# Swap of the key up-projection evacuation and the rope-key head copies between the scalar and vector engines, with the GpSimd filler schedule moved up one step

A Trainium2 kernel in raw Bass, reviewed for correctness before it was run.

## The reference

~~~python
import math
import jax, jax.numpy as jnp
from jax import lax
import numpy as np
D_MODEL = 1024
BATCH = 1
SEQ = 512
DEPTH = 1
CHUNK = 64
Q_BLOCK = 128
EPS = 1e-6
NEG_INF = -1e30
MLA_HEADS = 8
MLA_Q_RANK = 384
MLA_KV_RANK = 256
MLA_NOPE_DIM = 64
MLA_ROPE_DIM = 32
MLA_V_DIM = 64
ROPE_BASE = 10000.0
SWA_Q_HEADS = 16
SWA_KV_HEADS = 2
SWA_GROUP = SWA_Q_HEADS // SWA_KV_HEADS
SWA_HEAD_DIM = 64
SWA_WINDOW = 128
SWA_WINDOW_CHUNKS = SWA_WINDOW // CHUNK
REL_BUCKETS = 32
REL_MAX_DIST = 128
D_FF = 2816
N_BRANCHES = 2
IN_SIZES = (MLA_Q_RANK, MLA_KV_RANK, MLA_ROPE_DIM,
            SWA_Q_HEADS * SWA_HEAD_DIM, SWA_KV_HEADS * SWA_HEAD_DIM, SWA_KV_HEADS * SWA_HEAD_DIM)
D_IN = sum(IN_SIZES)
IN_SPLIT_POINTS = tuple(int(s) for s in np.cumsum(IN_SIZES)[:-1])
MLA_OUT = MLA_HEADS * MLA_V_DIM
SWA_OUT = SWA_Q_HEADS * SWA_HEAD_DIM
kernel_name = "chunk_causal_hybrid_mla_swa_block"
def rms_norm(x, g):
    xf = x.astype(jnp.float32)
    y = xf * lax.rsqrt(jnp.mean(xf * xf, axis=-1, keepdims=True) + EPS)
    return (y * g.astype(jnp.float32)).astype(x.dtype)
def swiglu(x, w1, w3, w2):
    return (jax.nn.silu(x @ w1) * (x @ w3)) @ w2
def rope_tables(seq_len):
    inv_freq = ROPE_BASE ** (-jnp.arange(0, MLA_ROPE_DIM, 2, dtype=jnp.float32) / MLA_ROPE_DIM)
    ang = jnp.arange(seq_len, dtype=jnp.float32)[:, None] * inv_freq[None, :]
    return jnp.cos(ang), jnp.sin(ang)
def apply_rope(x, cos, sin):
    xf = x.astype(jnp.float32)
    x1, x2 = jnp.split(xf, 2, axis=-1)
    out = jnp.concatenate([x1 * cos - x2 * sin, x2 * cos + x1 * sin], axis=-1)
    return out.astype(x.dtype)
def t5_bucket(n):
    half = REL_BUCKETS // 2
    max_exact = half // 2
    ret = jnp.where(n < 0, half, 0)
    n = jnp.abs(n)
    large = max_exact + (jnp.log(jnp.maximum(n, 1).astype(jnp.float32) / max_exact)
                         / math.log(REL_MAX_DIST / max_exact) * (half - max_exact)).astype(jnp.int32)
    large = jnp.minimum(large, half - 1)
    return ret + jnp.where(n < max_exact, n, large)
def band_rel_bias(rel_table):
    qi = jnp.arange(CHUNK, dtype=jnp.int32)[:, None]
    kk = jnp.arange(SWA_WINDOW_CHUNKS * CHUNK, dtype=jnp.int32)[None, :]
    dist = qi + (SWA_WINDOW_CHUNKS - 1) * CHUNK - kk
    bias = rel_table[t5_bucket(dist)]
    return jnp.transpose(bias, (2, 0, 1)).astype(jnp.float32)
def mla_attention(c_q, c_kv, k_pe, cos, sin, q_norm, w_uq, kv_norm, w_ukv):
    B, S, _ = c_q.shape
    q = (rms_norm(c_q, q_norm) @ w_uq).reshape(B, S, MLA_HEADS, MLA_NOPE_DIM + MLA_ROPE_DIM)
    q_nope, q_pe = q[..., :MLA_NOPE_DIM], q[..., MLA_NOPE_DIM:]
    kv = (rms_norm(c_kv, kv_norm) @ w_ukv).reshape(B, S, MLA_HEADS, MLA_NOPE_DIM + MLA_V_DIM)
    k_nope, v = kv[..., :MLA_NOPE_DIM], kv[..., MLA_NOPE_DIM:]
    q_pe = apply_rope(q_pe, cos[:, None, :], sin[:, None, :])
    k_pe = apply_rope(k_pe, cos, sin)
    scale = (MLA_NOPE_DIM + MLA_ROPE_DIM) ** -0.5
    outs = []
    for i in range(S // Q_BLOCK):
        q0, q1 = i * Q_BLOCK, (i + 1) * Q_BLOCK
        logits = (jnp.einsum('bqhd,bkhd->bhqk', q_nope[:, q0:q1], k_nope[:, :q1])
                  + jnp.einsum('bqhr,bkr->bhqk', q_pe[:, q0:q1], k_pe[:, :q1]))
        logits = logits.astype(jnp.float32) * scale
        q_chunk = jnp.arange(q0, q1) // CHUNK
        k_chunk = jnp.arange(q1) // CHUNK
        mask = k_chunk[None, :] <= q_chunk[:, None]
        logits = jnp.where(mask[None, None], logits, NEG_INF)
        p = jax.nn.softmax(logits, axis=-1).astype(v.dtype)
        outs.append(jnp.einsum('bhqk,bkhd->bqhd', p, v[:, :q1]))
    return jnp.concatenate(outs, axis=1).reshape(B, S, MLA_OUT)
def swa_attention(q, k, v, rel_bias, sinks):
    B, S, _ = q.shape
    n_chunks = S // CHUNK
    W = SWA_WINDOW_CHUNKS
    q = q.reshape(B, n_chunks, CHUNK, SWA_KV_HEADS, SWA_GROUP, SWA_HEAD_DIM)
    def band(t):
        t = t.reshape(B, n_chunks, CHUNK, SWA_KV_HEADS, SWA_HEAD_DIM)
        tp = jnp.pad(t, ((0, 0), (W - 1, 0), (0, 0), (0, 0), (0, 0)))
        return jnp.concatenate([tp[:, j:j + n_chunks] for j in range(W)], axis=2)
    kb, vb = band(k), band(v)
    logits = jnp.einsum('bcqhgd,bckhd->bchgqk', q, kb).astype(jnp.float32) * (SWA_HEAD_DIM ** -0.5)
    logits = logits + rel_bias.reshape(SWA_KV_HEADS, SWA_GROUP, CHUNK, W * CHUNK)
    key_chunk = (jnp.arange(n_chunks)[:, None]
                 + (jnp.arange(W * CHUNK) // CHUNK)[None, :] - (W - 1))
    valid = key_chunk >= 0
    logits = jnp.where(valid[None, :, None, None, None, :], logits, NEG_INF)
    sink = sinks.astype(jnp.float32).reshape(SWA_KV_HEADS, SWA_GROUP)[None, None, :, :, None, None]
    m = jnp.maximum(jnp.max(logits, axis=-1, keepdims=True), sink)
    p = jnp.exp(logits - m)
    denom = jnp.sum(p, axis=-1, keepdims=True) + jnp.exp(sink - m)
    p = (p / denom).astype(vb.dtype)
    o = jnp.einsum('bchgqk,bckhd->bcqhgd', p, vb)
    return o.reshape(B, S, SWA_OUT)
def setup_inputs(seed: int = 0) -> dict:
    key = jax.random.key(seed)
    ks = jax.random.split(key, 24)
    def dense(k, fan_in, fan_out):
        return jax.random.normal(k, (DEPTH, fan_in, fan_out), jnp.float32) * fan_in ** -0.5
    def gain(k, dim):
        return 1.0 + 0.01 * jax.random.normal(k, (DEPTH, dim), jnp.float32)
    return {
        "x": jax.random.normal(ks[0], (BATCH, SEQ, D_MODEL), jnp.float32),
        "ffn1_norm": gain(ks[1], D_MODEL),
        "ffn1_w1": dense(ks[2], D_MODEL, D_FF),
        "ffn1_w3": dense(ks[3], D_MODEL, D_FF),
        "ffn1_w2": dense(ks[4], D_FF, D_MODEL),
        "mix_norm": gain(ks[5], D_MODEL),
        "w_in": dense(ks[6], D_MODEL, D_IN),
        "mla_q_norm": gain(ks[7], MLA_Q_RANK),
        "mla_w_uq": dense(ks[8], MLA_Q_RANK, MLA_HEADS * (MLA_NOPE_DIM + MLA_ROPE_DIM)),
        "mla_kv_norm": gain(ks[9], MLA_KV_RANK),
        "mla_w_ukv": dense(ks[10], MLA_KV_RANK, MLA_HEADS * (MLA_NOPE_DIM + MLA_V_DIM)),
        "rel_table": 0.5 * jax.random.normal(ks[11], (REL_BUCKETS, SWA_Q_HEADS), jnp.float32),
        "swa_sinks": 0.5 * jax.random.normal(ks[12], (DEPTH, SWA_Q_HEADS), jnp.float32),
        "w_gate": dense(ks[13], D_MODEL, N_BRANCHES * D_MODEL),
        "w_o_mla": dense(ks[14], MLA_OUT, D_MODEL),
        "w_o_swa": dense(ks[15], SWA_OUT, D_MODEL),
        "w_out": dense(ks[16], D_MODEL, D_MODEL),
        "ffn2_norm": gain(ks[17], D_MODEL),
        "ffn2_w1": dense(ks[18], D_MODEL, D_FF),
        "ffn2_w3": dense(ks[19], D_MODEL, D_FF),
        "ffn2_w2": dense(ks[20], D_FF, D_MODEL),
        "final_norm": 1.0 + 0.01 * jax.random.normal(ks[21], (D_MODEL,), jnp.float32),
    }
def reference(x, ffn1_norm, ffn1_w1, ffn1_w3, ffn1_w2, mix_norm, w_in, mla_q_norm, mla_w_uq,
              mla_kv_norm, mla_w_ukv, rel_table, swa_sinks, w_gate, w_o_mla, w_o_swa, w_out,
              ffn2_norm, ffn2_w1, ffn2_w3, ffn2_w2, final_norm):
    S = x.shape[1]
    rel_bias = band_rel_bias(rel_table)
    cos, sin = rope_tables(S)
    for l in range(DEPTH):
        x = x + 0.5 * swiglu(rms_norm(x, ffn1_norm[l]), ffn1_w1[l], ffn1_w3[l], ffn1_w2[l])
        h = rms_norm(x, mix_norm[l])
        proj = h @ w_in[l]
        c_q, c_kv, k_pe, q_s, k_s, v_s = jnp.split(proj, IN_SPLIT_POINTS, axis=-1)
        y_mla = mla_attention(c_q, c_kv, k_pe, cos, sin, mla_q_norm[l], mla_w_uq[l],
                              mla_kv_norm[l], mla_w_ukv[l]) @ w_o_mla[l]
        y_swa = swa_attention(q_s, k_s, v_s, rel_bias, swa_sinks[l]) @ w_o_swa[l]
        g_mla, g_swa = jnp.split(jax.nn.sigmoid(h @ w_gate[l]), N_BRANCHES, axis=-1)
        x = x + (g_mla * y_mla + g_swa * y_swa) @ w_out[l]
        x = x + 0.5 * swiglu(rms_norm(x, ffn2_norm[l]), ffn2_w1[l], ffn2_w3[l], ffn2_w2[l])
    return rms_norm(x, final_norm)
_drawn_inputs = setup_inputs
def setup_inputs(seed=0):
    import zlib
    import numpy as np
    out = dict(_drawn_inputs(seed))
    spreads = {}
    factors = {'ffn1_norm': 8.0,
     'mix_norm': 8.0,
     'mla_q_norm': 22.916,
     'mla_kv_norm': 25.453,
     'swa_sinks': 8.0,
     'ffn2_norm': 47.033,
     'final_norm': 30.078,
     'rel_table': 3.924}
    for name, (base, spread) in spreads.items():
        noise = np.random.default_rng([zlib.crc32(name.encode()), seed]).standard_normal(out[name].shape)
        drawn = base * np.exp(spread * noise) if base else spread * noise
        out[name] = __import__('jax').numpy.asarray(drawn.astype(out[name].dtype))
    for name, factor in factors.items():
        out[name] = (out[name] * factor).astype(out[name].dtype)
    return out
~~~

## The kernel before

This version passed the check below.

Parts that the change does not touch are left out, as marked.

~~~python
import concourse.bass as bass
from concourse import mybir
from contextlib import ExitStack
import numpy as np
D, S, FF = 1024, 512, 2816
P = 128
KD = D // P
EPS = 1e-6
CHUNK = 64
NC = S // CHUNK
TT = S // P
NEG = -1e30
QR, KVR, ROPE, NOPE, VD = 384, 256, 32, 64, 64
MH = 8
SH, SKV, SD = 16, 2, 64
SG = SH // SKV
BUCKETS, MAX_DIST = 32, 128
BAND = 2 * CHUNK
NDIST = BAND + CHUNK - 1
PARTS = (8, 8, 6)
UNIT = 8 * P
STAGED, SPLIT = 4, 2
U_KS, U_VS, U_QS, U_LAT, U_KPE, U_UK, U_UV, U_UQ, U_GATE, U_OA, U_OB, U_OUT, U_MIX = (
    0, 1, 2, 10, 15, 16, 17, 18, 21, 37, 41, 49, 57)
G_QS, G_LAT, G_SUM, G_SPREAD, G_KPE, G_UK, G_UV, G_UQ, G_GATE, G_OA, G_OB, G_OUT, G_MIX = (
    2, (10, 11, 12, 14, 16), {"kv": 13, "q": 18}, {"kv": 15, "q": 23}, 17, 19, 24, 28, 36, 52, 60, 68, 76)
FFN_UNITS = 2 * sum(PARTS) + KD * len(PARTS)
MIX_U = MIX_G = FFN_UNITS
FFN2_U, FFN2_G = MIX_U + U_MIX, MIX_G + G_MIX
UNITS = FFN2_U + FFN_UNITS
W_STEPS, M_STEPS = NC * 2, MH * TT
STEPS = W_STEPS + M_STEPS
# ... lines 33 to 56 left out
def groups_by(u):
# ... lines 58 to 66 left out
    elif w < U_UQ:
        g = {U_KPE: G_KPE + 1, U_UK: G_UK + 4, U_UV: G_UV + 4}[w]
    elif w < U_GATE:
        g = G_UQ + (8 * (w - U_UQ) + 7) // 3 + 1
# ... lines 71 to 83 left out
def trunk_layer(nc, x_t, gains, ffn1_w1, ffn1_w3, ffn1_w2, ffn2_w1, ffn2_w3, ffn2_w2, w_in, w_kpe, w_uk,
# ... lines 85 to 87 left out
    ALU, ACT, AX = mybir.AluOpType, mybir.ActivationFunctionType, mybir.AxisListType
    bias_rows = nc.dram_tensor("bias_rows", [SH, CHUNK, NDIST], f32)
    with ExitStack() as ctx:
        def sb(name, shape, dt=f32, scope=ctx):
            return scope.enter_context(nc.sbuf_tensor(name, shape, dt))
        def sem(name):
            return ctx.enter_context(nc.semaphore(name))
# ... lines 95 to 113 left out
        with ExitStack() as ffn:
            h_hi = sb("h_hi", [P, max(PARTS), S], f32r, ffn)
            h_lo = sb("h_lo", [P, max(PARTS), S], f32r, ffn)
            a_rms = sb("a_rms", [P, 2, S], f32, ffn)
            silu = sb("silu", [P, 2, S], f32, ffn)
# ... lines 119 to 130 left out
        with ExitStack() as r:
            om = sb("om", [P, 2, MH // 2, S], f32r, r)
        km = sb("km", [P, MH, S], f32, mix)
        qm = sb("qm", [P, MH, S], f32, mix)
        vm = sb("vm", [P, TT, MH * VD], f32, mix)
# ... lines 136 to 143 left out
        bank = [ctx.enter_context(nc.psum_tensor(f"bank{b}", [P, S], f32)) for b in range(8)]
        O_BANK, S_BANK, T_BANK, RMS_BANK, SUM_BANK = 2, 4, 6, 6, 7
        def filler_bank(r):
            return bank[(3, 0, 1)[(r - G_LAT[0]) % 3]]
        staged_in = [sem(f"staged_in{n}") for n in range(STAGED)]
# ... lines 149 to 160 left out
        lat_hi_done, lat_ready = sem("lat_hi_done"), sem("lat_ready")
        kpe_step, kpe_ready, ks_clear = sem("kpe_step"), sem("kpe_ready"), sem("ks_clear")
        vband_banked, vband_ready = sem("vband_banked"), sem("vband_ready")
        q_nope, q_ready = sem("q_nope"), sem("q_ready")
# ... lines 165 to 174 left out
        NORM_TILES = (KD, KD, KVR // P, QR // P, KD, KD)
# ... lines 176 to 181 left out
        LATENT = {"kv": (NORM_KV, (0, 1)), "q": (NORM_Q, (2, 3, 4))}
        PLAN = fillers()
        POOL_OUT = (6, 7)
        M_SCALE = float(NOPE + ROPE) ** -0.5
        FFNS = ((0, 0, 0, ffn1_w1, ffn1_w3, ffn1_w2), (FFN2_U, FFN2_G, sum(PARTS), ffn2_w1, ffn2_w3, ffn2_w2))
# ... lines 187 to 206 left out
        PAIR_END = {W_STEPS + 2 * TT * (pair + 1) - 1: pair for pair in range(MH // 2)}
# ... lines 208 to 273 left out
        def _(pool):
# ... lines 275 to 299 left out
                                               h_hi[:, 2 * i + j, :].bitcast(f32), ALU.subtract)\
                                .then_inc(h_ready, 1)
                    loop(pool, nf // 2, hidden_lo)
                    fb += nf
                    if p == 0 and bring:
                        bring()
                clear_acc(n)
                if n == NORM_OUT:
                    for t in range(KD - 1):
                        add_square(n, t)
                else:
                    loop(pool, 2, lambda i: [add_square(n, t, i) for t in range(4)], first=1)
            def send_bias_rows():
                pool.wait_ge(rel_copied, 1)
                src = rel_rows[:, :].unsqueeze(1).to_broadcast([SH, CHUNK, NDIST])
                pool.dma_start(bias_rows.ap(), src).then_inc(rows_out, 16)
            pool.memset(minus_half[:, :], -0.5).then_inc(half_ready, 1)
            clear_acc(NORM_X1)
            for t in range(KD):
                add_square(NORM_X1, t)
            ffn_program(0, NORM_MIX, NORM_X1, send_bias_rows)
            pool.wait_ge(grp_ready, MIX_G)
            pool.memset(ks[:, :, :], 0.0).then_inc(ks_clear, 1)
            for n in (NORM_KV, NORM_Q):
                clear_acc(n)
            root(NORM_MIX)
            own = [root_ready, NORM_MIX + 1]
            def alone(semaphore, value):
                pool.wait_ge(*own)
                own[:] = [semaphore, value]
            def normalise(n):
                alone(swa_probs, n + 1)
                pool.wait_ge(swa_rden, n + 1)
                tiles = probs[:, n % 2, :].rearrange("p (t k) -> p t k", t=4)
                pool.tensor_tensor(tiles, tiles, rden[:, n % 2, :].unsqueeze(2).to_broadcast([P, 4, P]), ALU.mult)\
                    .then_inc(swa_probs, 1)
            def filler(kind, t, part):
                rope_rows = slice(NOPE, NOPE + ROPE)
                if kind == "latent" and part == 1:
                    n, first = (NORM_KV, 0) if t < 2 else (NORM_Q, 2)
                    alone(acc_done, sq_base[n] + t - first + 1)
                    add_square(n, t - first)
                elif kind == "sum":
                    alone(root_ready, LATENT[part][0] + 1)
                    root(LATENT[part][0])
                elif kind == "kpe" and part == 1:
                    alone(kpe_ready, 1)
                    pool.wait_ge(kpe_step, 2)
                    pool.tensor_tensor(km[rope_rows, 0, :], km[rope_rows, 0, :], rot[rope_rows, :], ALU.add)\
                        .then_inc(kpe_ready, 1)
                elif kind == "uq":
                    alone(q_ready, t + 1)
                    pool.wait_ge(grp_read, MIX_G + G_UQ + t + 1)
                    pool.tensor_tensor(qm[rope_rows, t, :], qm[rope_rows, t, :], rot[rope_rows, :], ALU.add)\
                        .then_inc(q_ready, 1)
            normalise(0)
            for n in range(STEPS):
                if n + 1 < W_STEPS:
                    normalise(n + 1)
                for piece in PLAN[n]:
                    filler(*piece)
            pool.wait_ge(*own)
            def summed_lo(i):
                for j in range(4):
                    pool.wait_ge(sum_hi_done, j + 1 + 4 * i)
                    pool.tensor_tensor(summed[:, 4 * i + j, 1, :], gsum[:, j % 2, :],
                                       summed[:, 4 * i + j, 0, :].bitcast(f32), ALU.subtract).then_inc(sum_ready, 1)
            loop(pool, 2, summed_lo)
            clear_acc(NORM_X2)
            loop(pool, 2, lambda i: [add_square(NORM_X2, t, i) for t in range(4)], first=1)
            ffn_program(sum(PARTS), NORM_OUT, NORM_X2)
            root(NORM_OUT)
            pool.wait_ge(out_scaled, KD)
            pool.wait_ge(rms_ready, spread_at[NORM_OUT])
            for k in POOL_OUT:
                pool.tensor_tensor(x[:, k, :], x[:, k, :], rms[:, :], ALU.mult).then_inc(pool_made, 1)
        @block.scalar
        def _(act):
            act.wait_ge(half_ready, 1)
            nc.scalar.activation(corr[:, :], minus_half[:, :], ACT.Copy).then_inc(table_in, 1)
            act.dma_start(gain[:, :, 0], gains).then_inc(gain_in, 16)
            act.dma_start(hot[:, :], onehot).then_inc(rel_in, 16)
            act.dma_start(rel[:, :], rel_table).then_inc(rel_in, 16)
            def split_hi(u, i=0):
                if isinstance(i, int) and u + 4 * i >= UNITS:
                    return
                act.wait_ge(staged_in[u % STAGED], 16 * (u // STAGED + 1) + 16 * i)
                if u >= SPLIT:
                    act.wait_ge(grp_ready, groups_by(u - SPLIT) + 4 * i)
                else:
                    wait_past(act, grp_ready, u - SPLIT + 1 + 4 * i)
                nc.scalar.activation(w_hi[:, u % SPLIT, :], staged[:, u % STAGED, :], ACT.Copy).then_inc(hi_done, 1)
            def square(n, src, t, i=0):
                s = sq_base[n] + t
                nc.scalar.activation(sq[:, s % 2, :], src, ACT.Square).then_inc(sq_done, 1)
            def square_free(n, t, i=0):
                wait_past(act, acc_done, sq_base[n] + t - 1 + 4 * i)
            def scale_hi(layer, t, i=0):
                k = 4 * i + t
                nc.scalar.activation(xg_hi[:, k, :], x[:, k, :], ACT.Copy,
                                     scale=gain[:, layer * KD + k, :]).then_inc(xg_hi_done, 1)
            def up_tile(u, g, f, j, i):
                split_hi(u + SPLIT, i)
                act.wait_ge(grp_read, g + 1 + 4 * i)
                nc.scalar.activation(silu[:, j, :], a_rms[:, j, :], ACT.Tanh, scale=0.5).then_inc(tanh_done, 1)
                split_hi(u + 1 + SPLIT, i)
                act.wait_ge(grp_read, g + 2 + 4 * i)
                nc.scalar.activation(h_hi[:, 2 * i + j, :], hid[:, j, :], ACT.Copy).then_inc(h_hi_done, 1)
            def down_tiles(u, g, n, layer, i, final=False):
                for j in range(4):
                    split_hi(u + j + SPLIT, i)
                    if n is None:
                        continue
                    square_free(n, j, i)
                    act.wait_ge(grp_read, g + j + 1 + 4 * i)
                    if layer is not None:
                        scale_hi(layer, j, i)
                    square(n, x[:, 4 * i + j, :], j, i)
                    if n == NORM_OUT:
                        k = 4 * i + j
                        nc.scalar.activation(x[:, k, :], x[:, k, :], ACT.Copy, scale=gain[:, 3 * KD + k, :])\
                            .then_inc(out_scaled, 1)
            def ffn_program(u, g, fb, n, layer):
                for p, nf in enumerate(PARTS):
# ... lines 424 to 426 left out
                    if p == 0:
                        for j in range(3):
                            split_hi(u + j + SPLIT)
                        for j in range(2):
# ... lines 431 to 434 left out
                            act.wait_ge(grp_read, g + 2 * j + 2)
                            nc.scalar.activation(h_hi[:, j, :], hid[:, j, :], ACT.Copy).then_inc(h_hi_done, 1)
                        with act.Fori(1, nf // 2) as i:
                            up(i)
# ... lines 439 to 455 left out
            for k in (KD - 2, KD - 1):
                square_free(NORM_X1, k)
                square(NORM_X1, x[:, k, :], k)
            ffn_program(0, 0, 0, NORM_MIX, 1)
            u, g = MIX_U, MIX_G
            def exponentials(n):
                b = bank[S_BANK + n % 2]
                act.wait_ge(max_ready, n + 1)
                if n >= 2:
                    act.wait_ge(t_ready, n - 1)
                if n < W_STEPS:
                    nc.scalar.activation(sinkd[:, n % 2, :], sinkd[:, n % 2, :], ACT.Exp)
                    for t in range(4):
                        e = nc.scalar.activation(probs[:, n % 2, t * P:(t + 1) * P], b[:, t * P:(t + 1) * P], ACT.Exp,
                                                 bias=nmax[:, n % 2, t:t + 1], accum_out=den[:, n % 2, t:t + 1])
                    e.then_inc(exp_done, 1)
                else:
                    keys = query_keys(m_step(n)[1])
                    nc.scalar.activation(probs[:, n % 2, 0:keys], b[:, 0:keys], ACT.Exp, bias=nmax[:, n % 2, 0:1],
                                         scale=M_SCALE, accum_out=den[:, n % 2, 0:1]).then_inc(exp_done, 1)
            def read_transposed(n):
                cols = S if n < W_STEPS else query_keys(m_step(n)[1])
                act.wait_ge(t_ready, n + 1)
                if n >= 2:
                    act.wait_ge(pv_done, n - 1)
                nc.scalar.activation(probs_t[:, n % 2, 0:cols], bank[T_BANK + n % 2][:, 0:cols], ACT.Copy)\
                    .then_inc(t_read, 1)
            def read_output(n):
                if n < W_STEPS:
                    c, half = n // 2, n % 2
                    act.wait_ge(pv_done, n + 1)
                    nc.scalar.activation(qs[:, 2 * half:2 * half + 2, c, :, :],
                                         bank[O_BANK][:, half * 2 * P:(half + 1) * 2 * P]
                                         .rearrange("p (a b c) -> p a b c", a=2, b=2),
                                         ACT.Copy).then_inc(o_read, 1)
                elif n in PAIR_END:
                    pair = PAIR_END[n]
                    act.wait_ge(pv_done, n + 1)
                    nc.scalar.activation(qm[:, 2 * pair, :], bank[O_BANK][:, :], ACT.Copy)\
                        .then_inc(o_read, 1)
            def om_hi(pairs):
                for pair in pairs:
                    act.wait_ge(s_ready, STEPS)
                    act.wait_ge(o_read, W_STEPS + pair + 1)
                    nc.scalar.activation(om[:, 0, pair, :], qm[:, 2 * pair, :], ACT.Copy).then_inc(om_hi_done, 1)
            def filler(kind, t, part):
                if kind == "latent" and part == 1:
                    n, first = (NORM_KV, 0) if t < 2 else (NORM_Q, 2)
                    act.wait_ge(grp_read, g + G_LAT[t] + 1)
                    square_free(n, t - first)
                    square(n, lat[:, t, :], t - first)
                elif kind == "round":
                    act.wait_ge(grp_read, g + G_SPREAD[part] + 1)
                    for k in LATENT[part][1]:
                        nc.scalar.activation(lat_hi[:, k, :], lat[:, k, :], ACT.Copy).then_inc(lat_hi_done, 1)
                elif kind == "uk":
                    act.wait_ge(kpe_ready, 1)
                    for h in range(max(2 * t, 1), 2 * t + 2):
                        nc.scalar.activation(km[NOPE:NOPE + ROPE, h, :], km[NOPE:NOPE + ROPE, 0, :], ACT.Copy)\
                            .then_inc(kpe_ready, 1)
                elif kind == "uv":
                    act.wait_ge(grp_read, g + G_UV + t)
                    act.wait_ge(grp_ready, g + G_UV + t + 1)
                    nc.scalar.activation(vm[:, t, :], filler_bank(G_UV + t)[:, :], ACT.Copy).then_inc(grp_read, 1)
                elif kind == "uq":
                    act.wait_ge(grp_ready, g + G_UQ + t + 1)
                    nc.scalar.activation(qm[0:NOPE, t, :], filler_bank(G_UQ + t)[0:NOPE, :], ACT.Copy)\
                        .then_inc(q_nope, 1)
                elif kind == "gate" and part == 1:
                    act.wait_ge(grp_read, g + G_GATE + t + 1)
                    nc.scalar.activation(gates[:, t // 2, t % 2, :], gates[:, t // 2, t % 2, :], ACT.Tanh,
                                         scale=0.5).then_inc(gate_tanh, 1)
            def split_next(pieces):
                for piece in pieces:
                    if used_up(*piece) is not None:
                        split_hi(u + used_up(*piece) + SPLIT)
            for w in range(U_LAT):
                if w == U_LAT - 1:
                    exponentials(0)
                split_hi(u + w + SPLIT)
                if w == 4:
                    act.wait_ge(vband_banked, 1)
                    for half in range(2):
                        nc.scalar.activation(vband[:, 4 * half:4 * half + 4, :].rearrange("p a b -> p (a b)"),
                                             bank[S_BANK + half][:, :], ACT.Copy).then_inc(vband_ready, 1)
            exponentials(1)
            for piece in PLAN[0]:
                filler(*piece)
            for n in range(STEPS):
                read_transposed(n)
                split_next(PLAN[n])
                if n >= 1:
                    read_output(n - 1)
                if n + 2 < STEPS:
                    exponentials(n + 2)
                for piece in PLAN[n + 1]:
                    filler(*piece)
            split_next(PLAN[STEPS])
            om_hi(range(3))
            read_output(STEPS - 1)
            om_hi((3,))
            split_next([("gate", 2 * KD - 1, 1)])
            filler("gate", 2 * KD - 1, 1)
            def swa_hi(k):
                act.wait_ge(grp_ready, g + G_OA)
                nc.scalar.activation(xg_hi[:, k, :].rearrange("p (c q) -> p c q", c=NC), qs[:, k // 2, :, k % 2, :],
                                     ACT.Copy).then_inc(swa_hi_done, 1)
            for d in range(KD):
                swa_hi(d)
                if d % 2 == 1:
                    split_hi(u + U_OA + d // 2 + SPLIT)
            def ob_tiles(i):
                for j in range(4):
                    split_hi(u + U_OB + j + SPLIT, i)
                    act.wait_ge(sum_made, j + 1 + 4 * i)
                    nc.scalar.activation(summed[:, 4 * i + j, 0, :], gsum[:, j % 2, :], ACT.Copy)\
                        .then_inc(sum_hi_done, 1)
            loop(act, 2, ob_tiles)
            loop(act, 2, lambda i: down_tiles(u + U_OUT, g + G_OUT, NORM_X2, 2, i))
            ffn_program(FFN2_U, FFN2_G, sum(PARTS), NORM_OUT, None)
            act.wait_ge(rms_banked, spread_at[NORM_OUT])
            nc.scalar.activation(rms[:, :], bank[RMS_BANK][:, :], ACT.Copy).then_inc(rms_ready, 1)
        @block.vector
        def _(dve):
# ... lines 580 to 688 left out
            def scores(n):
# ... lines 690 to 697 left out
                if n < W_STEPS:
                    c, half = n // 2, n % 2
                    tiles = b[:, :].rearrange("p (t k) -> p t k", t=4)
                    done(nc.vector.tensor_tensor(b[:, :], b[:, :],
                                                 bias[:, 2 * half:2 * half + 2].rearrange("p a b c -> p (a b c)"),
                                                 ALU.add))
                    if c == 0:
                        done(nc.vector.memset(tiles[:, :, 0:CHUNK], NEG))
                    done(nc.vector.reduce_max(smax[:, n % 2, :], tiles, AX.X))
                    done(nc.vector.tensor_tensor(smax[:, n % 2, :], smax[:, n % 2, :], sink[:, half, :], ALU.max))
                    nc.vector.tensor_tensor(sinkd[:, n % 2, :], sink[:, half, :], smax[:, n % 2, :], ALU.subtract)
                    nc.vector.tensor_scalar(nmax[:, n % 2, :], smax[:, n % 2, :], -1.0, None, ALU.mult)\
                        .then_inc(max_ready, 1)
                else:
                    keys = query_keys(m_step(n)[1])
                    done(nc.vector.tensor_tensor(b[:, keys - P:keys], b[:, keys - P:keys], mask_sb[:, :], ALU.add))
                    done(nc.vector.reduce_max(smax[:, n % 2, 0:1], b[:, 0:keys], AX.X))
                    nc.vector.tensor_scalar(nmax[:, n % 2, 0:1], smax[:, n % 2, 0:1], -M_SCALE, None, ALU.mult)\
                        .then_inc(max_ready, 1)
            dsteps = [0]
            def normalise(n):
                def done(ins):
                    ins.then_inc(den_step, 1)
                    dsteps[0] += 1
                    dve.wait_ge(den_step, dsteps[0])
                dve.wait_ge(exp_done, n + 1)
                if n < W_STEPS:
                    if n >= 2:
                        dve.wait_ge(swa_probs, n - 1)
                    done(nc.vector.tensor_tensor(den[:, n % 2, :], den[:, n % 2, :], sinkd[:, n % 2, :], ALU.add))
                    nc.vector.reciprocal(rden[:, n % 2, :], den[:, n % 2, :]).then_inc(swa_rden, 1)
                else:
                    keys = query_keys(m_step(n)[1])
                    if n < W_STEPS + 2:
                        dve.wait_ge(swa_probs, n - 1)
                    done(nc.vector.reciprocal(rden[:, n % 2, 0:1], den[:, n % 2, 0:1]))
                    nc.vector.tensor_scalar(probs[:, n % 2, 0:keys], probs[:, n % 2, 0:keys], rden[:, n % 2, 0:1],
                                            None, ALU.mult).then_inc(mla_probs, 1)
            def om_lo(pairs):
                for pair in pairs:
                    dve.wait_ge(om_hi_done, pair + 1)
                    nc.vector.tensor_tensor(om[:, 1, pair, :], qm[:, 2 * pair, :], om[:, 0, pair, :].bitcast(f32),
                                            ALU.subtract).then_inc(om_ready, 1)
            def filler(kind, t, part):
                if kind == "latent" and part == 1:
                    gg = g + G_LAT[t]
                    dve.wait_ge(grp_ready, gg + 1)
                    nc.vector.tensor_tensor(lat[:, t, :], filler_bank(G_LAT[t])[:, :], rms[:, :], ALU.mult).then_inc(grp_read, 1)
                elif kind == "sum":
                    n = LATENT[part][0]
                    variance(n, filler_bank(G_SUM[part]), grp_read)
                elif kind == "root":
                    rstd_columns(LATENT[part][0])
                elif kind == "spread":
                    n, tiles = LATENT[part]
                    gg = g + G_SPREAD[part]
                    dve.wait_ge(grp_ready, gg + 1)
                    dve.wait_ge(sq_done, sq_base[n + 1])
                    for k in tiles:
                        e = nc.vector.scalar_tensor_tensor(out=lat[:, k, :], in0=lat[:, k, :],
                                                           scalar=gain[:, 4 * KD + k, :],
                                                           in1=filler_bank(G_SPREAD[part])[:, :],
                                                           op0=ALU.mult, op1=ALU.mult)
                    e.then_inc(grp_read, 1)
                elif kind == "rest":
                    for k in LATENT[part][1]:
                        dve.wait_ge(lat_hi_done, k + 1)
                        nc.vector.tensor_tensor(lat_lo[:, k, :], lat[:, k, :], lat_hi[:, k, :].bitcast(f32),
                                                ALU.subtract).then_inc(lat_ready, 1)
                elif kind == "kpe" and part == 1:
                    gg = g + G_KPE
                    dve.wait_ge(grp_ready, gg + 1)
                    nc.vector.tensor_tensor(rot[0:2 * ROPE, :], filler_bank(G_KPE)[0:2 * ROPE, :], rms[0:2 * ROPE, :],
                                            ALU.mult).then_inc(grp_read, 1)
                    dve.wait_ge(grp_read, gg + 1)
                    nc.vector.tensor_tensor(km[NOPE:NOPE + ROPE, 0, :], rot[0:ROPE, :], rope_sb[0:ROPE, :], ALU.mult)\
                        .then_inc(kpe_step, 1)
                    nc.vector.tensor_tensor(rot[NOPE:NOPE + ROPE, :], rot[ROPE:2 * ROPE, :], rope_sb[ROPE:2 * ROPE, :],
                                            ALU.mult).then_inc(kpe_step, 1)
                elif kind == "uk":
                    gg = g + G_UK + t
                    b = filler_bank(G_UK + t)
                    dve.wait_ge(grp_ready, gg + 1)
                    nc.vector.tensor_copy(km[0:NOPE, 2 * t, :], b[0:NOPE, :])
                    nc.vector.tensor_copy(km[0:NOPE, 2 * t + 1, :], b[NOPE:2 * NOPE, :]).then_inc(grp_read, 1)
                elif kind == "uq":
                    gg = g + G_UQ + t
                    b = filler_bank(G_UQ + t)
                    lo, hi = slice(NOPE, NOPE + ROPE), slice(NOPE + ROPE, P)
                    dve.wait_ge(grp_ready, gg + 1)
                    if t == 0:
                        dve.wait_ge(grp_read, gg)
                    nc.vector.tensor_tensor(qm[lo, t, :], b[lo, :], rope_sb[lo, :], ALU.mult)
                    if t >= 1:
                        dve.wait_ge(q_ready, t)
                    else:
                        dve.wait_ge(kpe_ready, 1)
                    dve.wait_ge(q_nope, t + 1)
                    nc.vector.tensor_tensor(rot[lo, :], b[hi, :], rope_sb[hi, :], ALU.mult).then_inc(grp_read, 1)
                elif kind == "gate" and part == 1:
                    gg = g + G_GATE + t
                    dve.wait_ge(grp_ready, gg + 1)
                    nc.vector.tensor_tensor(gates[:, t // 2, t % 2, :], filler_bank(G_GATE + t)[:, :], rms[:, :],
                                            ALU.mult)\
                        .then_inc(grp_read, 1)
            def split_next(pieces):
                for piece in pieces:
                    if used_up(*piece) is not None:
                        split_lo(u + used_up(*piece) + SPLIT)
            for w in range(U_LAT):
                if w == 0:
                    split_lo(u + SPLIT)
                    variance(NORM_MIX, bank[SUM_BANK], var_ready)
                    rstd_columns(NORM_MIX)
                if w == 1:
                    split_lo(u + 1 + SPLIT)
                    read_rms(NORM_MIX)
                    b = bank[(g + U_KS) % 4]
                    dve.wait_ge(ks_clear, 1)
                    for h in range(SKV):
                        rows = slice(h * SD, (h + 1) * SD)
                        e = nc.vector.tensor_tensor(ks[rows, h, CHUNK:CHUNK + S], b[rows, :], rms[rows, :], ALU.mult)
                    e.then_inc(grp_read, 1)
                    dve.wait_ge(grp_ready, g + U_VS + 1)
                    nc.vector.memset(vs_t[:, 0:CHUNK], 0.0)
                    nc.vector.tensor_tensor(vs_t[:, CHUNK:CHUNK + S], bank[(g + U_VS) % 4][:, :], rms[:, :], ALU.mult)\
                        .then_inc(grp_read, 1)
                if w == U_LAT - 1:
                    dve.wait_ge(bias_in, 16 * SG)
                    scores(0)
                if w >= U_QS:
                    dve.wait_ge(grp_ready, g + w + 1)
                    t = w - U_QS
                    nc.vector.scalar_tensor_tensor(out=qs[:, t // 2, :, t % 2, :],
                                                   in0=bank[(g + w) % 4][:, :].rearrange("p (c q) -> p c q", c=NC),
                                                   scalar=float(SD) ** -0.5,
                                                   in1=rms[:, :].rearrange("p (c q) -> p c q", c=NC),
                                                   op0=ALU.mult, op1=ALU.mult).then_inc(grp_read, 1)
                    split_lo(u + w + SPLIT)
            normalise(0)
            scores(1)
            for piece in PLAN[0]:
                filler(*piece)
            for n in range(STEPS):
                if n + 1 < STEPS:
                    normalise(n + 1)
                if n + 2 < STEPS:
                    scores(n + 2)
                split_next(PLAN[n])
                for piece in PLAN[n + 1]:
                    filler(*piece)
            split_next(PLAN[STEPS])
            om_lo(range(4))
            filler("gate", 2 * KD - 1, 1)
            split_next([("gate", 2 * KD - 1, 1)])
            for d in range(KD):
# ... lines 854 to 891 left out
        def _(pe):
# ... lines 893 to 969 left out
            def scores(n):
# ... lines 971 to 984 left out
                else:
                    h, i = m_step(n)
                    if i == 0:
                        pe.wait_ge(q_ready, h + 1)
                        pe.wait_ge(kpe_ready, MH)
                    rows = slice(0, NOPE + ROPE)
                    nc.tensor.matmul(b[:, 0:query_keys(i)], qm[rows, h, norm_rows(i)], km[rows, h, 0:query_keys(i)],
                                     start=True, stop=True).then_inc(s_ready, 1)
            pair_product(u, g, from_x, KD, arrive=(xg_ready, KD))
# ... lines 994 to 1046 left out
            def next_bank(r):
                pe.wait_ge(grp_read, g + r - 2)
                return filler_bank(r)
            def half_product(uu, r, half, width=P):
                if half == 0:
                    unit_ready(uu)
                    next_bank(r)
                for k in range(4 * half, 4 * half + 4):
                    last = three(filler_bank(r)[0:width, :], slice(k * width, (k + 1) * width), uu, *from_x(k),
                                 k == 0, k == KD - 1)
                if half == 1:
                    last.then_inc(grp_ready, 1)
            def filler(kind, t, part):
                if kind == "latent":
                    half_product(u + U_LAT + t, G_LAT[t], part)
                elif kind == "kpe":
                    half_product(u + U_KPE, G_KPE, part, 2 * ROPE)
                elif kind == "gate":
                    half_product(u + U_GATE + t, G_GATE + t, part)
# ... lines 1066 to 1069 left out
                elif kind == "uk":
                    unit_ready(u + U_UK)
                    o = next_bank(G_UK + t)[:, :]
                    pe.wait_ge(lat_ready, 2)
                    for k in range(2):
# ... lines 1075 to 1088 left out
                elif kind == "uq":
# ... lines 1090 to 1096 left out
                    last.then_inc(grp_ready, 1)
            filler(*PLAN[0][0])
            scores(1)
            for piece in PLAN[0][1:]:
                filler(*piece)
            for n in range(STEPS):
                if n + 2 < STEPS:
# ... lines 1104 to 1107 left out
                elif n > W_STEPS and n % 2 == 0:
                    mla_values(n - 2)
                for piece in PLAN[n + 1]:
                    filler(*piece)
            filler("gate", 2 * KD - 1, 0)
            mla_values(STEPS - 2)
            filler("gate", 2 * KD - 1, 1)
            pe.wait_ge(om_ready, MH // 2)
            for d in range(KD):
                uu, gg = u + U_OA + d // 2, g + G_OA + d
                unit_ready(uu)
                if d < 2:
                    pe.wait_ge(grp_read, gg - 1)
                o = bank_free(gg)[:, :]
                for k in range(4):
                    tile = d % 2 * 4 + k
# ... lines 1124 to 1153 left out
def constants():
    onehot = (np.arange(BUCKETS)[:, None] == buckets()[None, :]).astype(np.float32)
    inv = np.float32(10000.0) ** (-np.arange(0, ROPE, 2, dtype=np.float32) / np.float32(ROPE))
    ang = inv[:, None] * np.arange(S, dtype=np.float32)[None, :]
    cos, sin = np.cos(ang), np.sin(ang)
# ... lines 1159 to 1162 left out
def lay_out(a):
# ... lines 1164 to 1169 left out
    kv0 = QR + KVR
    swap = np.concatenate([np.arange(ROPE // 2, ROPE), np.arange(ROPE // 2)])
    q0 = kv0 + ROPE
    k0 = q0 + SH * SD
    heads = np.arange(SH).reshape(SKV, SG).T.reshape(-1)
# ... lines 1175 to 1177 left out
    kpe = np.concatenate([kpe, kpe[:, swap]], axis=1)
    uq = w_uq.reshape(QR, MH, NOPE + ROPE)
    uq = np.concatenate([uq, uq[:, :, NOPE + swap]], axis=2)
    uq = uq.reshape(3, P, MH, P).transpose(2, 0, 1, 3).reshape(3, 8, P, P).transpose(0, 2, 1, 3)
    ukv = w_ukv.reshape(KVR, MH, NOPE + VD)
    uk = tiles(ukv[:, :, :NOPE].reshape(KVR, MH * NOPE))
    uv = ukv[:, :, NOPE:].reshape(2, P, MH * VD).transpose(1, 0, 2)
    gate = tiles(a["w_gate"][0]).reshape(2, KD, P, D).transpose(1, 0, 2, 3)
    oa = tiles(a["w_o_mla"][0]).reshape(4, 2, P, 4 * P).transpose(0, 2, 1, 3)
# ... lines 1187 to 1192 left out
    for n in (1, 2):
        for w in ("w1", "w3", "w2"):
            out[f"ffn{n}_{w}"] = tiles(a[f"ffn{n}_{w}"][0])
    out.update(w_in=tiles(big), w_kpe=kpe.reshape(KD, P, 2 * ROPE).transpose(1, 0, 2).reshape(P, -1),
               w_uk=uk.transpose(1, 0, 2).reshape(P, -1), w_uv=uv.reshape(P, -1), w_uq=uq.reshape(3, P, UNIT),
               w_gate=gate.reshape(16, P, D), w_oa=oa.reshape(4, P, UNIT), w_ob=tiles(ob), w_out=tiles(a["w_out"][0]),
# ... lines 1199 to 1201 left out
def kernel(**inputs):
# ... lines 1203 to 1206 left out
    for name, a in lay_out({k: np.asarray(v) for k, v in inputs.items()}).items():
        a = np.ascontiguousarray(a)
        arrays[f"in_{name}"] = a
        args[name] = nc.dram_tensor(f"in_{name}", a.shape, mybir.dt.from_np(a.dtype), kind="ExternalInput").ap()
    args["out"] = nc.dram_tensor("out", (P, KD, S), mybir.dt.float32, kind="ExternalOutput").ap()
# ... lines 1212 to 1216 left out
~~~

## The change

The vector engine is relieved of evacuating the four `uk` PSUM groups. The scalar engine now copies them into the nope rows of `km`, and the vector engine takes over the SBUF copies of the rotated key rows from head 0 to the other heads. GpSimd runs `PLAN[n + 1]` in step `n`, as the other engines do, so that the rotated key is ready when the vector engine waits for it. One extra wait in `spread` keeps the increments of `grp_read` in group order.

~~~diff
--- before.py
+++ after.py
@@ -352,12 +352,14 @@
                     pool.wait_ge(grp_read, MIX_G + G_UQ + t + 1)
                     pool.tensor_tensor(qm[rope_rows, t, :], qm[rope_rows, t, :], rot[rope_rows, :], ALU.add)\
                         .then_inc(q_ready, 1)
             normalise(0)
+            for piece in PLAN[0]:
+                filler(*piece)
             for n in range(STEPS):
                 if n + 1 < W_STEPS:
                     normalise(n + 1)
-                for piece in PLAN[n]:
+                for piece in PLAN[n + 1]:
                     filler(*piece)
             pool.wait_ge(*own)
             def summed_lo(i):
                 for j in range(4):
@@ -508,12 +510,13 @@
                     act.wait_ge(grp_read, g + G_SPREAD[part] + 1)
                     for k in LATENT[part][1]:
                         nc.scalar.activation(lat_hi[:, k, :], lat[:, k, :], ACT.Copy).then_inc(lat_hi_done, 1)
                 elif kind == "uk":
-                    act.wait_ge(kpe_ready, 1)
-                    for h in range(max(2 * t, 1), 2 * t + 2):
-                        nc.scalar.activation(km[NOPE:NOPE + ROPE, h, :], km[NOPE:NOPE + ROPE, 0, :], ACT.Copy)\
-                            .then_inc(kpe_ready, 1)
+                    act.wait_ge(grp_read, g + G_UK + t)
+                    act.wait_ge(grp_ready, g + G_UK + t + 1)
+                    b = filler_bank(G_UK + t)
+                    nc.scalar.activation(km[0:NOPE, 2 * t, :], b[0:NOPE, :], ACT.Copy)
+                    nc.scalar.activation(km[0:NOPE, 2 * t + 1, :], b[NOPE:2 * NOPE, :], ACT.Copy).then_inc(grp_read, 1)
                 elif kind == "uv":
                     act.wait_ge(grp_read, g + G_UV + t)
                     act.wait_ge(grp_ready, g + G_UV + t + 1)
                     nc.scalar.activation(vm[:, t, :], filler_bank(G_UV + t)[:, :], ACT.Copy).then_inc(grp_read, 1)
@@ -752,8 +755,9 @@
                     n, tiles = LATENT[part]
                     gg = g + G_SPREAD[part]
                     dve.wait_ge(grp_ready, gg + 1)
                     dve.wait_ge(sq_done, sq_base[n + 1])
+                    dve.wait_ge(grp_read, gg)
                     for k in tiles:
                         e = nc.vector.scalar_tensor_tensor(out=lat[:, k, :], in0=lat[:, k, :],
                                                            scalar=gain[:, 4 * KD + k, :],
                                                            in1=filler_bank(G_SPREAD[part])[:, :],
@@ -774,13 +778,12 @@
                         .then_inc(kpe_step, 1)
                     nc.vector.tensor_tensor(rot[NOPE:NOPE + ROPE, :], rot[ROPE:2 * ROPE, :], rope_sb[ROPE:2 * ROPE, :],
                                             ALU.mult).then_inc(kpe_step, 1)
                 elif kind == "uk":
-                    gg = g + G_UK + t
-                    b = filler_bank(G_UK + t)
-                    dve.wait_ge(grp_ready, gg + 1)
-                    nc.vector.tensor_copy(km[0:NOPE, 2 * t, :], b[0:NOPE, :])
-                    nc.vector.tensor_copy(km[0:NOPE, 2 * t + 1, :], b[NOPE:2 * NOPE, :]).then_inc(grp_read, 1)
+                    dve.wait_ge(kpe_ready, 1)
+                    for h in range(max(2 * t, 1), 2 * t + 2):
+                        nc.vector.tensor_copy(km[NOPE:NOPE + ROPE, h, :], km[NOPE:NOPE + ROPE, 0, :])\
+                            .then_inc(kpe_ready, 1)
                 elif kind == "uq":
                     gg = g + G_UQ + t
                     b = filler_bank(G_UQ + t)
                     lo, hi = slice(NOPE, NOPE + ROPE), slice(NOPE + ROPE, P)
~~~

## The check

The check is the build for the chip, then a run in the instruction-level simulator with its race detector on. The run must end, and the outputs must be finite and agree with the reference within bounds. The ways it can end:

A. it passes
B. a data race: two accesses to the same memory (SBUF, PSUM or DRAM) that nothing orders, a PSUM bank conflict among them
C. a semaphore race: a wait that different increments can meet, or an increment or clear that is not ordered with a wait and can change what the wait sees
D. deadlock or hang: instructions wait on each other for ever, whether the build finds the cycle, the simulator stops, or the run times out
E. NaN or inf turns up in an output or on the way
F. wrong values: finite, but they differ from the reference by more than the check allows
G. a read of memory that was never written or still holds another tile's data, or an access out of bounds
H. the build refuses the kernel: no space, an operand or instruction that the hardware rules do not allow, or a check of the builder such as low-precision accumulation
I. the chip stops the program with an error

## The review, before the run

**`grp_read` order (most at risk).** One counter is raised by two engines. In this stretch group 18 (`sum` q) is DVE, 19–22 (`uk`) are now ACT, 23 (`spread` q) is DVE, 24–27 (`uv`) are ACT, and 28 onward (`uq`) is DVE.
- ACT enters `uk` with `act.wait_ge(grp_read, g + G_UK + t)`, so increments 0–18 precede its first one.
- DVE could have raised 23 early, but `dve.wait_ge(grp_read, gg)` in `spread` waits for the full 23. For kv (group 15) all recent increments are DVE's own, so the wait is harmless.
- 23 to 24 is covered by the existing `uv` wait, and 27 to 28 by `if t == 0: dve.wait_ge(grp_read, gg)`.

The count per group is still one: only the second ACT copy carries `.then_inc(grp_read, 1)`. ACT completes in order, a pattern `exponentials` already uses.

**PSUM banks.** The three filler banks rotate. `next_bank(r)` waits for `g + r - 2`, which means group r−3 has been read. ACT waits for `grp_ready` before reading, and DVE no longer touches the `uk` banks. No two engines meet in one bank and quadrant.

**`km` nope rows (ACT writes, PE reads).** PE's first MLA score waits for `q_ready` 1. Pool raises it after `grp_read` reaches `G_UQ + 1` = 29, which includes all four ACT increments.

**`km` rope rows.** Head 0 is finished by Pool, which raises `kpe_ready` to 1, and DVE waits for that. DVE then copies 1 + 2 + 2 + 2 = 7 heads, giving 8 = `MH`, PE's wait value. The first increment can only be Pool's. ACT (partitions 0–63) and DVE (64–95) write disjoint rows.

**Overlay of `om` on `km`.** `om` is allocated in its own scope `r` just before `km`, so the two probably share space. `om_hi` waits for `s_ready` at `STEPS`, which follows every read of `km` and transitively both writers. `om_lo` follows `om_hi_done`.

**Deadlock (the place that deserves the least trust, since `fillers()` is not shown).**
- DVE now waits for Pool's `kpe_ready` inside `PLAN[k]`, at its iteration k−1.
- Under the old Pool order, `PLAN[k]` came after `normalise(k+1)`, which needs DVE's iteration k. A `kpe` and a `uk` in the same step would have locked.
- The new order is `normalise(k)`, `PLAN[k]`, `normalise(k+1)`. Pool's `PLAN[k]` needs only what DVE, ACT and PE do in iteration k−1, and those need at most Pool's `normalise(k)` and the pieces listed earlier in `PLAN[k]`.
- At k = 0, Pool needs ACT's `PLAN[0]`, behind `exponentials(1)`, DVE `scores(1)` and PE `scores(1)`. None of these needs `normalise(1)`.
- ACT blocking on PE's `uk` is the same shape as the existing `uv` branch.
- DVE `spread` q waits for ACT `uk` 3, which is earlier in the plan. ACT `round` q waits for that `spread` and is naturally listed after it.
- `PLAN[STEPS]` exists, since the other engines index it. Pool ignores gate pieces.

**Pool hazards after the shift.** `alone` still chains every operation. `clear_acc` for kv and q precedes `root(NORM_MIX)`, whose `root_ready` is waited for in `normalise(0)`. `uq` still waits for DVE's second product, and DVE still waits for `q_ready` t before rewriting `rot`.

**Operand rules.** `km[0:NOPE, 2 * t + 1, :]` from `b[NOPE:2 * NOPE, :]` shifts partitions 64 to 0 on ACT. Both starts are quadrant-aligned with 64 rows, and the old DVE copy made the same shift. The Trainium skill's page "PSUM — Partial Sum Buffer" lets ScalarE read PSUM.

**Numerics.** These are fp32 copies on both engines, and `ACT.Copy` already moves `vm` and the nope rows of `qm`. Every row of `km` that PE reads (0–95, eight heads) is written.

Chances: A 90%, B 2%, C 2%, D 3%, E 0.5%, F 1%, G 0.5%, H 1%, I 0%.

Forecast: A.

## The result

The version passed the check.

## Which parts matter

Each of these was run through the same check:

- the change without its part at lines 512 to 515 (from `act.wait_ge(kpe_ready, 1)`) of the kernel before: failed with a data race ("RaceCondition: Single-core race (core 0) / WRITE(km) without proper synchronization with prior op WRITE(km) which is DVE instruction #335, but this WRITE is only synchronized with DVE instructions through #332. / Prior Instruction I-3756 : DVE TensorCopy wait:S[kpe_ready]>=1 out=[dt.float32@km_set+262656:[[4096, 32], [1, 512]]] in=[dt.float32@km_set+262144:[[4096, 32], [1, 512]]]  update:S[kpe_ready]++1")
- the change without its part at lines 756 to 756 (from `for k in tiles:`) of the kernel before: passed the check
- the change without its part at lines 778 to 782 (from `gg = g + G_UK + t`) of the kernel before: failed with a data race ("PsumBankConflict: PSUM bank conflict (core 0): Activation READ(bank3) and the earlier DVE READ(bank3) both use PSUM bank 3, partitions 0-31, and nothing orders them: the earlier instruction is DVE instruction #335 and engine Activation is only synchronized with DVE instructions through #334. Two engines may not access one 2048-byte PSUM bank within the same 32-partition quadrant at the same time, reads included and whether or not their bytes overlap (here partitions 0-63 on DVE and 0-63 on Activation): the bank is one single-ported RAM per partition and ")

## Why

The change passes because each moved piece of work kept its order with the other engines.

**The two `uk` bodies had to be exchanged together.** The groups are `G_UK` + t = 19 to 22, and `filler_bank` gives them banks 3, 0, 1 and 3. After the change only ACT reads these four groups, after `act.wait_ge(grp_ready, g + G_UK + t + 1)`. PE takes the bank of a `uk` group only after `pe.wait_ge(grp_read, g + r - 2)`, so group 22 waits until group 19 has been read.

- With the vector part left out, both engines read group 19. The check reported "Activation READ(bank3) and the earlier DVE READ(bank3)", both on partitions 0-63.
- With the scalar part left out, both engines write the rope rows. The check reported a `WRITE(km)` not ordered with a DVE TensorCopy. That copy's output offset 262656 is 512 past its input offset 262144, so it writes head 1 from head 0, the single copy of t = 0. The printed text does not name the engine of the second write. Under that exclusion the ACT body still contains the old copy of the same head.

**`kpe_ready`.** The first increment can only be GpSimd's, because DVE starts with `dve.wait_ge(kpe_ready, 1)`. DVE then adds 1 + 2 + 2 + 2 = 7, which gives 8, the value PE waits for in `pe.wait_ge(kpe_ready, MH)`. Starting the first range at head 0 would have added a ninth increment and a copy of head 0 onto itself (not run).

**Nope rows of `km`.** PE's first MLA score waits for `q_ready` 1. GpSimd raises it after `grp_read` reaches `MIX_G` + 29, which includes the four ACT increments. The first ACT copy of a pair carries no increment; the second, later on the same engine, carries it for both.

**`grp_read`.** ACT waits for `g + G_UK + t`, so groups up to 18 come before its first increment. At the other end, `dve.wait_ge(grp_read, gg)` holds DVE's group 23 behind all four of ACT's `uk` increments. The version without that wait also passed, so the check does not depend on it.

A second chain may explain this. DVE reaches `PLAN[j]` after `normalise(j)`, which waits for `exp_done` j + 1. ACT raises that count in `exponentials(j)`, after its own `PLAN[j - 2]`. If the last `uk` piece stands at least two steps before `spread` q, the increments are already in order. The step numbers come from `fillers()`, which is not printed, so whether this chain made the wait unnecessary is not settled.

**GpSimd's step shift.** Under the old GpSimd order, `PLAN[k]` stood behind `normalise(k + 1)`, which waits for DVE's `swa_rden` k + 2. DVE raises that in iteration k, after its own `PLAN[k]` in iteration k - 1. If the second half of `kpe` and the first `uk` share step k, with k + 1 below `W_STEPS`, DVE would wait in `uk` for GpSimd's `kpe_ready`, while GpSimd, still at `normalise(k + 1)`, would wait for DVE. Moving GpSimd to `PLAN[n + 1]` removes that cycle. The change without this part is not run, so whether the plan ever places the two in one step is open.

## On a chip

The Trainium skill's page "PSUM — Partial Sum Buffer" says that the chip neither arbitrates nor stalls when two engines meet in one bank and quadrant, so on a chip too the `uk` evacuation rests on the semaphores traced in the code. No chip run is shown, so the speed of the new split between the engines is open, as is the ScalarE copy from partitions 64-127 of PSUM to partitions 0-63 of `km`, which here rests on the build and the simulator alone.

## The review in hindsight

The forecast was right. The deciding step was to number the groups (18 on DVE, 19–22 on ACT, 23 on DVE, 24–27 on ACT) and to match each handover of `grp_read` with a wait. The `kpe_ready` count, 1 + 7 = 8, closed the other half. The two runs that leave out one `uk` body fit the review's statements that DVE no longer touches the `uk` banks and that the two engines write disjoint rows.

One step is looser than it reads. The line "DVE could have raised 23 early, but `dve.wait_ge(grp_read, gg)` in `spread` waits for the full 23" names a wait that does order group 23, but that DVE could otherwise have raised it early is not shown: the version without the wait passes. The `exp_done` count that DVE's `normalise` waits for already places it behind ACT's plan pieces from two steps earlier, and the review did not look at that chain. This does not touch the verdict.

Naming the deadlock question as the place of least trust was fair. The old-order cycle was worked out correctly, with the condition that `kpe` and `uk` share a step, and no run tests that part.

## What to carry to other kernels

When two engines exchange jobs, treat both bodies as one change: leaving out either side here made both engines touch the same memory, and a read against a read in one PSUM bank and quadrant was enough to fail. Renumber the increments of every shared counter by engine and find a wait at each handover. A wait whose removal still passes may be covered by another chain of semaphores, so look for such a chain and trace it before calling the wait either necessary or useless.
